# A change to a kernel

A Trainium2 kernel in raw Bass. Each change is traced through the code before it is run; then its result is given, and at the end why.

## The inputs

From the reference program:

~~~python
D_MODEL = 1024
BATCH = 1
SEQ = 512
DEPTH = 1
HEAD_DIM = 64
A_HEADS = 4
A_VDIM = 2 * HEAD_DIM
B_HEADS = 8
B_KV_HEADS = 2
B_GROUP = B_HEADS // B_KV_HEADS
A_OUT = A_HEADS * A_VDIM
B_OUT = B_HEADS * HEAD_DIM
D_MIX = A_OUT + B_OUT
A_QK = A_HEADS * 2 * HEAD_DIM
B_Q = B_HEADS * HEAD_DIM
B_KV = B_KV_HEADS * HEAD_DIM
SPLITS = (A_QK, A_QK, A_OUT, B_Q, B_KV, B_KV)
D_IN_PROJ = sum(SPLITS)
Q_BLOCK = 128
GRID_W = 64
ROPE_THETA = 10000.0
EPS = 1e-6
N_EXPERTS = 32
TOP_K = 4
D_EXPERT = 1024
SWIGLU_LIMIT = 7.0
SWIGLU_ALPHA = 1.702
MOE_BLOCK = 256
kernel_name = "hymba_diffattn_axialgqa_moe_encoder"
_drawn_inputs = setup_inputs
def setup_inputs(seed: int = 0) -> dict:
    key = jax.random.key(seed)
    ks = jax.random.split(key, 24)
    f = jnp.float32
    def nrm(k, shape, scale):
        return jax.random.normal(k, shape, f) * scale
    def gain(k, shape):
        return 1.0 + 0.02 * jax.random.normal(k, shape, f)
    L = DEPTH
    return {
        "x": jax.random.normal(ks[0], (BATCH, SEQ, D_MODEL), f),
        "norm1_g": gain(ks[1], (L, D_MODEL)),
        "w_in": nrm(ks[2], (L, D_MODEL, D_IN_PROJ), D_MODEL ** -0.5),
        "a_qnorm_g": gain(ks[3], (L, HEAD_DIM)),
        "a_knorm_g": gain(ks[4], (L, HEAD_DIM)),
        "a_lq1": nrm(ks[5], (L, HEAD_DIM), 0.1),
        "a_lk1": nrm(ks[6], (L, HEAD_DIM), 0.1),
        "a_lq2": nrm(ks[7], (L, HEAD_DIM), 0.1),
        "a_lk2": nrm(ks[8], (L, HEAD_DIM), 0.1),
        "a_subln_g": gain(ks[9], (L, A_VDIM)),
        "b_qnorm_g": gain(ks[10], (L, HEAD_DIM)),
        "b_knorm_g": gain(ks[11], (L, HEAD_DIM)),
        "w_out": nrm(ks[12], (L, D_MIX, D_MODEL), D_MIX ** -0.5),
        "norm2_g": gain(ks[13], (L, D_MODEL)),
        "router_w": nrm(ks[14], (L, D_MODEL, N_EXPERTS), D_MODEL ** -0.5),
        "router_b": nrm(ks[15], (L, N_EXPERTS), 0.01),
        "w_gate": nrm(ks[16], (L, N_EXPERTS, D_MODEL, D_EXPERT), D_MODEL ** -0.5),
        "b_gate": nrm(ks[17], (L, N_EXPERTS, D_EXPERT), 0.01),
        "w_up": nrm(ks[18], (L, N_EXPERTS, D_MODEL, D_EXPERT), D_MODEL ** -0.5),
        "b_up": nrm(ks[19], (L, N_EXPERTS, D_EXPERT), 0.01),
        "w_down": nrm(ks[20], (L, N_EXPERTS, D_EXPERT, D_MODEL), D_EXPERT ** -0.5),
        "b_down": nrm(ks[21], (L, N_EXPERTS, D_MODEL), 0.01),
    }
def setup_inputs(seed=0):
    import zlib
    import numpy as np
    out = dict(_drawn_inputs(seed))
    spreads = {}
    factors = {'a_lq1': 98.944,
     'b_qnorm_g': 8.0,
     'b_knorm_g': 6.511,
     'b_gate': 8.0,
     'b_up': 23.065,
     'b_down': 8.0,
     'a_knorm_g': 3.071,
     'router_b': 2.729}
    for name, (base, spread) in spreads.items():
        noise = np.random.default_rng([zlib.crc32(name.encode()), seed]).standard_normal(out[name].shape)
        drawn = base * np.exp(spread * noise) if base else spread * noise
        out[name] = __import__('jax').numpy.asarray(drawn.astype(out[name].dtype))
    for name, factor in factors.items():
        out[name] = (out[name] * factor).astype(out[name].dtype)
    return out
~~~

## The kernel

This version passes the check below. Parts that the changes do not touch are left out, as marked.

~~~python
from contextlib import ExitStack
import numpy as np
import concourse.bass as bass
from concourse import mybir
F32 = mybir.dt.float32
F32R = mybir.dt.float32r
I32 = mybir.dt.int32
U32 = mybir.dt.uint32
ALU = mybir.AluOpType
ACT = mybir.ActivationFunctionType
AX = mybir.AxisListType
P = 128
SEQ = 512
D = 1024
T = SEQ // P
C = D // P
HD = 64
NQK = 26
NCH = NQK // 2
VW = 640
WIN = 2304
PAIRS = 8
NU = T * PAIRS
EPS = 1e-6
LAM_INIT = 0.2
SCALE = HD ** -0.5
E = 32
TOPK = 4
SLOTS = 96
OVER = SEQ * TOPK // SLOTS
NB = E + OVER + 3
NX = NB - E
NTHR = (SEQ - 1) // SLOTS
FAR = 4096.0
LIMIT = 7.0
ALPHA = 1.702
HALF = D // 2
UNITS = 2 * C
RING = 4
ROWS = SEQ + SLOTS
K_ID, K_TRI, K_ONE, K_SLOT, K_BIDX, K_E32, K_THR, K_CUM, K_SPARE = (
    0, 128, 256, 384, 480, 480 + NX, 512 + NX, 520 + NX, 584 + NX)
K_HALF = K_SPARE + 1
K_W = K_HALF + 1
C_G1, C_G2, C_RW = 0, C, 2 * C
C_W = C_RW + C * E
V_GAIN, V_LAM, V_SUB = 0, 4 * HD, 8 * HD
V_W = V_SUB + 128
# ... lines 49 to 61 left out
    def freqs(dim):
        return np.float32(10000.0) ** (-(np.arange(0, dim, 2, dtype=np.float32) / np.float32(dim)))
# ... lines 64 to 78 left out
def encoder_layer(nc, x, w_in, w_out, w_gate, w_up, w_down, b_down, router_b,
                  consts, rope_c, slot_c, cols_c, bias_c, vecs_c, out, h2_rows):
    with ExitStack() as ctx:
        def sb(name, shape, dt=F32):
            return ctx.enter_context(nc.sbuf_tensor(name, shape, dt))
        def sem(name):
            return ctx.enter_context(nc.semaphore(name))
        bank = [ctx.enter_context(nc.psum_tensor(f"bank{i}", [P, 512], F32)) for i in range(8)]
        W = sb("weights", [P, 3 * C * D])
        w_in_sb = W[:, 0:C * WIN].rearrange("p (c n) -> p c n", c=C)
        wg = W[:, 0:C * D].rearrange("p (c n) -> p c n", c=C)
        wu = W[:, C * D:2 * C * D].rearrange("p (c n) -> p c n", c=C)
        wd = W[:, 2 * C * D:3 * C * D].rearrange("p (c n) -> p c n", c=C)
        w_out_sb = wd
        xres = sb("xres", [P, T, D])
        region2 = sb("region2", [P, T * D])
        xT = region2[:, :].rearrange("p (c s) -> p c s", c=C)
        o_nat = region2[:, :].rearrange("p (t d) -> p t d", t=T)
# ... lines 97 to 99 left out
        bd = W[0:E, 7 * D:8 * D]
        h2T = W[:, 8 * D:9 * D].rearrange("p (c s) -> p c s", c=C)
        oT = W[:, 9 * D:11 * D].rearrange("p (b c s) -> p b c s", b=2, c=C)
        GT = sb("GT", [E, P])
# ... lines 104 to 111 left out
        CS = C * SLOTS
# ... lines 113 to 115 left out
        def late(n, parts=P):
            taken[0] += n
            assert taken[0] <= NCH * SEQ
            return region4[0:parts, taken[0] - n:taken[0]]
# ... lines 120 to 126 left out
        tab_e = late(NB)
        tab_base = late(NB)
# ... lines 129 to 133 left out
        V = sb("V", [P, T, VW])
        v_flat = V[:, :, :].rearrange("p t n -> p (t n)")
        y_sb = v_flat[:, 0:D]
# ... lines 137 to 141 left out
        K = sb("K", [P, K_W])
# ... lines 143 to 156 left out
        subg = sb("subg", [P, 128])
# ... lines 158 to 165 left out
        M = sb("M", [P, T, E])
        R = sb("R", [P, T, E, 3])
# ... lines 168 to 174 left out
        ident = K[:, K_ID:K_ID + P]
# ... lines 176 to 185 left out
        wu_in = [sem(f"wu_in{j}") for j in range(C // 2)]
        wd_in = [sem(f"wd_in{j}") for j in range(C // 2)]
# ... lines 188 to 196 left out
        pT_tr, pT_act, pT_dve, pv_done, oA_out, oB_out, o_ready = (
            sem("pT_tr"), sem("pT_act"), sem("pT_dve"), sem("pv_done"), sem("oA_out"), sem("oB_out"), sem("o_ready"))
        oT_tr, oT_ready, op_done, res_ready = sem("oT_tr"), sem("oT_ready"), sem("op_done"), sem("res_ready")
        x1_ss, h2_ready, h2T_tr, h2T_ready = sem("x1_ss"), sem("h2_ready"), sem("h2T_tr"), sem("h2T_ready")
        h2_stored = sem("h2_stored")
        lg_done, lg_read, nv_ready, e4_ready, route_ready = (
            sem("lg_done"), sem("lg_read"), sem("nv_ready"), sem("e4_ready"), sem("route_ready"))
        rank_done, pos_ready, GT_tr, GT_ready, bd_done, acc_ready, acc_stored = (
            sem("rank_done"), sem("pos_ready"), sem("GT_tr"), sem("GT_ready"), sem("bd_done"), sem("acc_ready"),
            sem("acc_stored"))
        cnt_done, nbc_ready, cum_done, table_ready = (
            sem("cnt_done"), sem("nbc_ready"), sem("cum_done"), sem("table_ready"))
        zero_ready = sem("zero_ready")
# ... lines 210 to 220 left out
        NCONST = 4
        ORDER = [(t, g) for t in range(T) for g in ((0, 1, 3, 4, 2) if t < T - 2 else (0, 1, 3, 4))] + [(T - 2, 2), (T - 1, 2)]
        def before(t, g):
            return max(i + 1 for i, (_, h) in enumerate(ORDER[:ORDER.index((t, g))]) if h == g)
        EARLY = {1: 0, 5: 5, 7: 7}
        LATE = {1: 1, 2: 2, 3: 3, 4: 4, 5: 6, 7: 8}
        NEXT = {0: 9, 1: 10}
        STEPS = 11
        def steps_beside(n, late):
            t, p = divmod(n, PAIRS)
            if late:
                return [(t - 1, LATE[p])] if t >= 1 and p in LATE else []
            last = [(t - 2, NEXT[p])] if t >= 2 and p in NEXT else []
            return last + ([(t - 1, EARLY[p])] if t >= 1 and p in EARLY else [])
        h2_dram = h2_rows
        block = ctx.enter_context(nc.Block())
        def psum_pair(b, n):
            return [bank[b + i][:, 0:4 * n].rearrange("p (c s) -> p c s", c=4) for i in range(2)]
        gate_ps, up_ps, xt_ps = psum_pair(0, SLOTS), psum_pair(2, SLOTS), psum_pair(6, SLOTS)
        y_ps = [bank[4], bank[5]]
        slot_ps = bank[6][0:SLOTS, 4 * SLOTS:4 * SLOTS + 3]
        @block.sync
        def _(sp):
            for t in range(T):
                sp.dma_start(xres[:, t, :], x[t * P:(t + 1) * P, :]).then_inc(x_in[t], 16)
                if t == 0:
                    sp.dma_start(K[:, :], consts).then_inc(K_in, 16)
                    sp.dma_start(cols[:, :], cols_c).then_inc(cols_in, 16)
                    sp.dma_start(w_in_sb[:, 0, :], w_in[0:P, :]).then_inc(win_in[0], 16)
            for c in range(1, C):
                sp.dma_start(w_in_sb[:, c, :], w_in[c * P:(c + 1) * P, :]).then_inc(win_in[c], 16)
                if c == 2:
                    sp.dma_start(rope, rope_c).then_inc(const_in, 16)
                    sp.dma_start(vecs[:, :], vecs_c.to_broadcast((P, V_W))).then_inc(const_in, 16)
                    sp.dma_start(rb[:, :], router_b).then_inc(const_in, 16)
                    sp.dma_start(R[:, :, :, :].rearrange("p t e k -> p t (e k)"), slot_c).then_inc(const_in, 16)
            def load(dst, src, e, j, arrived):
                s = src[e, 2 * j * P:(2 * j + 2) * P, :] if isinstance(e, int) else \
                    src[bass.ds(e, 1), 2 * j * P:(2 * j + 2) * P, :].rearrange("a r n -> (a r) n")
                sp.dma_start(dst[:, 2 * j:2 * j + 2, :], s.rearrange("(c p) n -> p c n", p=P)).then_inc(arrived[j], 16)
            sp.wait_ge(proj_done, 5 * T)
            sp.dma_start(bd, b_down).then_inc(bd_in, 16)
            sp.wait_ge(qk_rope, T)
            sp.wait_ge(qkT_tr, 4 * T)
            sp.dma_start(w_out_sb, w_out.rearrange("(c p) n -> p c n", p=P)).then_inc(wout_in, 16)
            for j in range(3):
                load(wg, w_gate, 0, j, wg_in)
            sp.wait_ge(pv_done, NU)
            sp.dma_start(bias, bias_c).then_inc(bias_in, 16)
            for j in (2, 3):
                load(wu, w_up, 0, j, wu_in)
            sp.wait_ge(op_done, 2 * T)
            for j in range(C // 2):
                load(wd, w_down, 0, j, wd_in)
            load(wu, w_up, 0, 1, wu_in)
            sp.wait_ge(lg_done, T)
            load(wu, w_up, 0, 0, wu_in)
            sp.wait_ge(bd_done, 2 * T)
            load(wg, w_gate, 0, 3, wg_in)
            def gate_in(b, e):
                for j in range(C // 2):
                    sp.wait_ge(gate_used, (b - 1) * C + 2 * j + 2)
                    load(wg, w_gate, e, j, wg_in)
            def up_in(b, e):
                for j in range(C // 2):
                    sp.wait_ge(up_used, (b - 1) * C + 2 * j + 2)
                    load(wu, w_up, e, j, wu_in)
            def down_in(b, e):
                for j in range(C // 2):
                    sp.wait_ge(lo_ready, (b - 1) * UNITS + RING * j + RING)
                    load(wd, w_down, e, j, wd_in)
# ... lines 292 to 304 left out
        def _(pe):
# ... lines 306 to 315 left out
            def proj(t, g, c):
                n0, n1 = 512 * g, min(512 * g + 512, WIN)
                last = mm(bank[g][:, 0:n1 - n0], xT[:, c, t * P:(t + 1) * P], w_in_sb[:, c, n0:n1],
                          start=(c == 0), stop=(c == C - 1))
                if c == C - 1:
                    last.then_inc(proj_done, 1)
            def qk_transposes(t):
                pe.wait_ge(qk_rope, t + 1)
                for k in range(4):
                    w = 4 * t + k
                    pe.wait_ge(xT_ready, 2 * T)
                    if w >= 3:
                        pe.wait_ge(qkT_ready, w - 2)
                    for j in range(4 * k, min(4 * k + 4, NCH)):
                        last = tr(bank[5 + w % 3][:, (j % 4) * P:(j % 4 + 1) * P],
                                  qk[t % 2][:, 2 * j:2 * j + 2, :].rearrange("p a d -> p (a d)"), ident)
                    last.then_inc(qkT_tr, 1)
# ... lines 333 to 345 left out
            def scores(n):
                qt, p = divmod(n, PAIRS)
                if n >= 2:
                    pe.wait_ge(exp_done, 2 * n - 2)
                kc = 4 + p if p < 4 else 12
                qc = p if p < 4 else 8 + p - 4
                for m in range(2):
                    r = slice(HD * m, HD * m + HD)
                    last = mm(bank[2 * (n % 2) + m][:, :], qkT[r, qc, qt * P:(qt + 1) * P], qkT[r, kc, :],
                              start=True, stop=True)
                last.then_inc(sc_done, 1)
            def p_transposes(n):
# ... lines 358 to 364 left out
                else:
                    pe.wait_ge(exp_done, 2 * n + 2)
                    if n % PAIRS >= 5 or qt >= 1:
                        pe.wait_ge(pT_dve, 4 * qt + p - 4)
                for m in range(1 if p < 4 else 2):
                    for j in range(4):
                        last = tr(bank[4 + m][:, j * P:(j + 1) * P], prob[:, n % 3, m, j * P:(j + 1) * P], ident)
                last.then_inc(pT_tr, 1)
            def pv(n):
                qt, p = divmod(n, PAIRS)
                pe.wait_ge(pT_act, n + 1)
                o = bank[6][:, (n % 4) * P:(n % 4 + 1) * P]
                if p < 4:
                    if p >= 1:
                        pe.wait_ge(oA_out, 4 * qt + p)
                    elif qt >= 1:
                        pe.wait_ge(oB_out, 4 * qt)
                    for j in range(4):
                        last = mm(o, probT[:, n % 2, 0, j, :], V[:, j, p * P:(p + 1) * P], start=(j == 0), stop=(j == 3))
                else:
                    pe.wait_ge(pT_dve, 4 * qt + p - 3)
                    if p == 4:
                        pe.wait_ge(oA_out, 4 * qt + 4)
                    else:
                        pe.wait_ge(oB_out, 4 * qt + p - 4)
                    for m in range(2):
                        for j in range(4):
                            last = mm(o[:, m * HD:(m + 1) * HD], probT[:, n % 2, m, j, :],
                                      V[:, j, 512 + m * HD:512 + (m + 1) * HD], start=(j == 0), stop=(j == 3))
                last.then_inc(pv_done, 1)
            def after(t, k):
                b7 = bank[7]
                if k == 0:
                    pe.wait_ge(o_ready, t + 1)
                    if t == 0:
                        pe.wait_ge(qkT_ready, 4 * T)
                    else:
                        pe.wait_ge(acc_ready, 2 * t)
                elif k == 1:
                    pe.wait_ge(oT_ready, 2 * t + 1)
                if k < 2:
                    for j in range(4):
                        last = tr(b7[:, j * P:(j + 1) * P], o_nat[:, t, (4 * k + j) * P:(4 * k + j + 1) * P], ident)
                    last.then_inc(oT_tr, 1)
                elif k < 4:
                    pe.wait_ge(oT_ready, 2 * t + 2)
                    pe.wait_ge(wout_in, 16)
                    if k == 3:
                        pe.wait_ge(res_ready, 2 * t + 1)
                    for c in range(C):
                        last = mm(b7[:, :], oT[:, t % 2, c, :], w_out_sb[:, c, (k - 2) * 512:(k - 1) * 512],
                                  start=(c == 0), stop=(c == C - 1))
                    last.then_inc(op_done, 1)
                elif k < 6:
                    pe.wait_ge(h2_ready, t + 1)
                    if k == 4:
                        pe.wait_ge(res_ready, 2 * t + 2)
                    else:
                        pe.wait_ge(h2T_ready, 2 * t + 1)
                    for j in range(4):
                        last = tr(b7[:, j * P:(j + 1) * P], o_nat[:, t, (4 * (k - 4) + j) * P:(4 * (k - 4) + j + 1) * P], ident)
                    last.then_inc(h2T_tr, 1)
                elif k == 6:
                    pe.wait_ge(h2T_ready, 2 * t + 2)
                    for c in range(C):
                        mm(b7[:, 0:E], h2T[:, c, :], rw[:, c, :], start=(c == 0), stop=False)
                    pe.wait_ge(const_in, 16 * NCONST)
                    mm(b7[:, 0:E], K[0:1, K_ONE:K_ONE + P], rb[:, :], start=False, stop=True).then_inc(lg_done, 1)
                elif k == 7:
                    pe.wait_ge(route_ready, t + 1)
                    for s in range(t):
                        mm(b7[:, 0:E], K[:, K_ONE:K_ONE + P], M[:, s, :], start=(s == 0), stop=False)
                    mm(b7[:, 0:E], K[:, K_TRI:K_TRI + P], M[:, t, :], start=(t == 0), stop=True).then_inc(rank_done, 1)
                elif k == 8:
                    pe.wait_ge(pos_ready, t + 1)
                    tr(b7[0:E, P:2 * P], R[:, t, :, 1], ident).then_inc(GT_tr, 1)
                else:
                    pe.wait_ge(GT_ready, t + 1)
                    pe.wait_ge(bd_in, 16)
                    if k == 10:
                        pe.wait_ge(acc_ready, 2 * t + 1)
                    mm(b7[:, :], GT[:, :], bd[:, (k - 9) * 512:(k - 8) * 512], start=True, stop=True).then_inc(bd_done, 1)
            pe.wait_ge(qkT_ready, 4 * T)
            pe.wait_ge(proj_out, 5 * T)
            scores(0)
            scores(1)
            for n in range(NU):
                if n + 2 < NU:
# ... lines 453 to 455 left out
                p_transposes(n)
                if n >= 1:
                    pv(n - 1)
                for t, k in steps_beside(n, True):
                    after(t, k)
            pv(NU - 1)
            for k in (9, 10):
                after(T - 2, k)
            for k in range(8):
                after(T - 1, k)
            for t in range(T):
                last = mm(bank[4][0:E, 0:1], M[:, t, :], K[:, K_ONE:K_ONE + 1], start=(t == 0), stop=(t == T - 1))
            last.then_inc(cnt_done, 1)
            def slot_sums(b):
                pe.wait_ge(hot_ready, b + 1)
                if not isinstance(b, int) or b > 0:
                    pe.wait_ge(gidx_ready, b)
                for t in range(T):
                    last = mm(slot_ps, onehot[:, t, :], Rcur[:, t, :], start=(t == 0), stop=(t == T - 1))
                last.then_inc(slot_done, 1)
            def row_transposes(b):
                pe.wait_ge(gathered, 16 * (b + 1))
                if not isinstance(b, int) or b > 0:
                    pe.wait_ge(xg_ready, b)
                for c in range(C):
                    last = tr(xt_ps[c // 4][:, c % 4, :], xrow[0:SLOTS, c * P:(c + 1) * P], ident[0:SLOTS, 0:SLOTS])
                last.then_inc(xr_tr, 1)
            def product(w, arrived, xt, ps, used, b):
                for c in range(C):
                    if c % 2 == 0:
                        pe.wait_ge(arrived[c // 2], 16 * (b + 1))
                    for f in range(C):
                        last = mm(ps[f // 4][:, f % 4, :], w[:, c, f * P:(f + 1) * P], xt[:, c, :],
                                  start=(c == 0 and f % 4 == 0), stop=(c == C - 1), skip_group_check=True)
                    last.then_inc(used, 1)
            def gate(b):
                pe.wait_ge(xg_ready, b + 1)
                if not isinstance(b, int) or b > 0:
                    pe.wait_ge(g_read, b)
                product(wg, wg_in, xg, gate_ps, gate_used, b)
            def up(b):
                pe.wait_ge(xu_ready, b + 1)
                if not isinstance(b, int) or b > 0:
                    pe.wait_ge(u_read, b)
                product(wu, wu_in, xu, up_ps, up_used, b)
            def down(b):
                pe.wait_ge(mid_lo_ready, b + 1)
                if not isinstance(b, int) or b > 0:
                    pe.wait_ge(y_ready, b)
                for u in range(UNITS):
                    c, h = divmod(u, 2)
                    y = y_ps[h][0:SLOTS, :]
                    pe.wait_ge(lo_ready, UNITS * b + u + 1)
                    mm(y, mid_hi[:, c, :], w_hi[:, u % RING, :], start=(c == 0), stop=False)
                    mm(y, mid_hi[:, c, :], w_lo[:, u % RING, :], start=False, stop=False)
                    mm(y, mid_lo[:, c, :], w_hi[:, u % RING, :], start=False, stop=(c == C - 1)).then_inc(down_used, 1)
            slot_sums(0)
            pe.wait_ge(nbc_ready, 1)
            mm(bank[4][:, 0:2 * E], nbc[:, :], K[0:E, K_CUM:K_CUM + 2 * E], start=True, stop=True).then_inc(cum_done, 1)
            for k in range(8, STEPS):
                after(T - 1, k)
            pe.wait_ge(acc_ready, 2 * T)
            row_transposes(0)
            slot_sums(1)
            gate(0)
            row_transposes(1)
            slot_sums(2)
            up(0)
# ... lines 524 to 533 left out
        def _(act):
            A = nc.scalar.activation
            steps = [0]
            def link(ins):
                steps[0] += 1
                ins.then_inc(act_step, 1)
                act.wait_ge(act_step, steps[0])
            for t in range(T):
                act.wait_ge(x_in[t], 16)
                if t:
                    act.wait_ge(xss, t)
                A(xsq, xres[:, t, :], ACT.Square, accum_out=st[:, t:t + 1]).then_inc(xss, 1)
            act.wait_ge(lam_dot, 1)
            A(st[:, 10:12], st[:, 8:10], ACT.Exp).then_inc(lam_exp, 1)
# ... lines 548 to 568 left out
            def qkT_evacuate(t):
                for k in range(4):
                    act.wait_ge(qkT_tr, 4 * t + k + 1)
                    n = min(4, NCH - 4 * k)
                    A(qkT[:, 4 * k:4 * k + n, t * P:(t + 1) * P],
                      bank[5 + (4 * t + k) % 3][:, 0:n * P].rearrange("p (j s) -> p j s", j=n), ACT.Copy).then_inc(qkT_ready, 1)
# ... lines 575 to 580 left out
            def exps(n):
                act.wait_ge(max_ready, n + 1)
                if n >= 3:
                    act.wait_ge(pT_tr, n - 2)
                if n >= 4:
                    act.wait_ge(rcp_done, n - 3)
                for m in range(2):
                    A(prob[:, n % 3, m, :], bank[2 * (n % 2) + m][:, :], ACT.Exp, bias=nmx[:, n % 4, m:m + 1],
                      scale=SCALE, accum_out=rs[:, n % 4, m:m + 1]).then_inc(exp_done, 1)
            def pT_evacuate(n):
                act.wait_ge(pT_tr, n + 1)
                if n >= 2:
                    act.wait_ge(pv_done, n - 1)
                A(probT[:, n % 2, 0, :, :].rearrange("p j q -> p (j q)"), bank[4][:, :], ACT.Copy).then_inc(pT_act, 1)
            def oA_evacuate(n):
                qt, p = divmod(n, PAIRS)
                if p < 4:
                    act.wait_ge(pv_done, n + 1)
                    A(o_nat[:, qt, p * P:(p + 1) * P], bank[6][:, (n % 4) * P:(n % 4 + 1) * P], ACT.Copy).then_inc(oA_out, 1)
            def after(t, k):
                if k < 2:
                    act.wait_ge(oT_tr, 2 * t + k + 1)
                    if t >= 2:
                        act.wait_ge(op_done, 2 * (t - 1))
                    A(oT[:, t % 2, 4 * k:4 * k + 4, :].rearrange("p c s -> p (c s)"), bank[7][:, :], ACT.Copy).then_inc(oT_ready, 1)
                elif k == 3:
                    act.wait_ge(res_ready, 2 * t + 2)
                    if t:
                        act.wait_ge(lg_done, t)
                    A(h2T.rearrange("p c s -> p (c s)"), xres[:, t, :], ACT.Square, accum_out=st[:, 16 + t:17 + t]).then_inc(x1_ss, 1)
                elif k == 6:
                    act.wait_ge(nv_ready, t + 1)
                    A(e4[:, 0:4], v8[:, 0:4], ACT.Exp, bias=e4[:, 4:5], accum_out=e4[:, 5:6]).then_inc(e4_ready, 1)
                elif k == 8:
                    act.wait_ge(GT_tr, t + 1)
                    if t:
                        act.wait_ge(bd_done, 2 * t)
                    A(GT[:, :], bank[7][0:E, P:2 * P], ACT.Copy).then_inc(GT_ready, 1)
            exps(0)
            exps(1)
# ... lines 621 to 624 left out
                    after(t, k)
                pT_evacuate(n)
                if n >= 1:
                    oA_evacuate(n - 1)
                for t, k in steps_beside(n, True):
                    after(t, k)
            for k in range(STEPS):
                after(T - 1, k)
            def copy_xT(b):
                act.wait_ge(xg_ready, b + 1)
                if not isinstance(b, int) or b > 0:
                    act.wait_ge(up_used, C * b)
                A(xu, xg, ACT.Copy).then_inc(xu_ready, 1)
            def sigmoid(b):
                act.wait_ge(g_ready, b + 1)
                A(sig, gact, ACT.Sigmoid, scale=ALPHA).then_inc(sig_ready, 1)
            def high_parts(b, u0, u1):
                for u in range(u0, u1):
                    c, h = divmod(u, 2)
                    if u % RING == 0:
                        act.wait_ge(wd_in[u // RING], 16 * (b + 1))
                    if not isinstance(b, int) or b > 0 or u >= RING:
                        act.wait_ge(down_used, UNITS * b + u + 1 - RING)
                    A(w_hi[:, u % RING, :], wd[:, c, h * HALF:(h + 1) * HALF], ACT.Copy).then_inc(hi_ready, 1)
            def mid_high(b):
                act.wait_ge(mid_ready, b + 1)
                if not isinstance(b, int) or b > 0:
                    act.wait_ge(down_used, UNITS * b)
                A(mid_hi[:, :, :], mid, ACT.Copy).then_inc(mid_hi_ready, 1)
            def rows_out(b):
                act.wait_ge(down_used, UNITS * (b + 1))
                act.wait_ge(now_ready, b + 1)
                if isinstance(b, int) and b == 0:
                    act.wait_ge(acc_stored, 16 * (T + 1))
                else:
                    act.wait_ge(scattered, 16 * b)
                A(y_sb[0:SLOTS, 0:512], y_ps[0][0:SLOTS, :], ACT.Copy, scale=gnow[:, 0:1])
                A(y_sb[0:SLOTS, 512:D], y_ps[1][0:SLOTS, :], ACT.Copy, scale=gnow[:, 0:1]).then_inc(y_ready, 1)
            copy_xT(0)
            sigmoid(0)
# ... lines 665 to 679 left out
        def _(dve):
            v = nc.vector
            steps = [0]
            def link(ins):
                steps[0] += 1
                ins.then_inc(dve_step, 1)
                dve.wait_ge(dve_step, steps[0])
            asked = [0]
            def rms(out, ss, width):
                asked[0] += 1
                v.tensor_scalar(out, ss, 1.0 / width, EPS, ALU.mult, ALU.add).then_inc(mean_ready, 1)
                dve.wait_ge(root_ready, asked[0])
# ... lines 692 to 734 left out
            def row_max(n):
                dve.wait_ge(sc_done, n + 1)
                for m in range(2):
                    lastk = v.tensor_reduce(mx[:, n % 4, m:m + 1], bank[2 * (n % 2) + m][:, :], AX.X, ALU.max)
                link(lastk)
                v.tensor_scalar(nmx[:, n % 4, :], mx[:, n % 4, :], -SCALE, None, ALU.mult).then_inc(max_ready, 1)
            def combine(n):
                qt, p = divmod(n, PAIRS)
                dve.wait_ge(exp_done, 2 * n + 2)
                if p >= 4:
                    v.reciprocal(rr[:, n % 4, :], rs[:, n % 4, :]).then_inc(rcp_done, 1)
                    return
                v.reciprocal(rr[:, n % 4, :], rs[:, n % 4, :]).then_inc(rcp_done, 1)
                dve.wait_ge(rcp_done, n + 1)
                v.tensor_tensor(nla[:, n % 4:n % 4 + 1], rr[:, n % 4, 1:2], st[:, 12:13], ALU.mult)
                a, c = prob[:, n % 3, 0, :], prob[:, n % 3, 1, :]
                link(v.tensor_scalar(a, a, rr[:, n % 4, 0:1], None, ALU.mult))
                v.scalar_tensor_tensor(out=a, in0=c, scalar=nla[:, n % 4:n % 4 + 1], in1=a, op0=ALU.mult,
                                       op1=ALU.add).then_inc(comb_done, 1)
            def pT_evacuate(n):
                if n % PAIRS >= 4:
                    dve.wait_ge(pT_tr, n + 1)
                    if n >= 2:
                        dve.wait_ge(pv_done, n - 1)
                    v.tensor_copy(probT[:, n % 2, 1, :, :].rearrange("p j q -> p (j q)"), bank[5][:, :]).then_inc(pT_dve, 1)
            def oB_evacuate(n):
                qt, p = divmod(n, PAIRS)
                if p >= 4:
                    dve.wait_ge(pv_done, n + 1)
                    dve.wait_ge(rcp_done, n + 1)
                    v.tensor_tensor(o_nat[:, qt, 512:1024].rearrange("p (g j d) -> p g j d", g=2, j=4)[:, :, p - 4, :],
                                    bank[6][:, (n % 4) * P:(n % 4 + 1) * P].rearrange("p (m d) -> p m d", m=2),
                                    rr[:, n % 4, :].unsqueeze(2).to_broadcast((P, 2, HD)), ALU.mult).then_inc(oB_out, 1)
            def sub_norm(qt):
                dve.wait_ge(oA_out, 4 * qt + 4)
                o = o_nat[:, qt, 0:512].rearrange("p (h d) -> p h d", h=4)
                s3 = sq.rearrange("p (h d) -> p h d", h=4)
                link(v.tensor_tensor(s3, o, o, ALU.mult))
                link(v.tensor_reduce(sub[:, 0:4], s3, AX.X, ALU.add))
                rms(sub[:, 4:8], sub[:, 0:4], 128)
                link(v.tensor_tensor(o, o, sub[:, 4:8].unsqueeze(2).to_broadcast((P, 4, P)), ALU.mult))
                link(v.tensor_tensor(o, o, subg[:, :].unsqueeze(1).to_broadcast((P, 4, P)), ALU.mult))
            def after(t, k):
                b7 = bank[7]
                if k in (2, 3):
                    h = k - 2
                    dve.wait_ge(op_done, 2 * t + h + 1)
                    xx = xres[:, t, h * 512:(h + 1) * 512]
                    v.tensor_tensor(xx, b7[:, :], xx, ALU.add).then_inc(res_ready, 1)
                    if k == 3:
                        dve.wait_ge(x1_ss, t + 1)
                        rms(st[:, 20 + t:21 + t], st[:, 16 + t:17 + t], D)
                        dve.wait_ge(oT_tr, 2 * t + 2)
                        v.tensor_scalar(o_nat[:, t, :], xres[:, t, :], st[:, 20 + t:21 + t], None, ALU.mult).then_inc(h2_ready, 1)
                elif k in (4, 5):
                    h = k - 4
                    dve.wait_ge(h2T_tr, 2 * t + h + 1)
                    if t:
                        dve.wait_ge(lg_done, t)
                    v.tensor_tensor(h2T[:, 4 * h:4 * h + 4, :], b7[:, :].rearrange("p (c s) -> p c s", c=4),
                                    g2[:, 4 * h:4 * h + 4].unsqueeze(2).to_broadcast((P, 4, P)), ALU.mult).then_inc(h2T_ready, 1)
                elif k == 6:
                    dve.wait_ge(lg_done, t + 1)
                    link(v.tensor_copy(lg[:, :], b7[:, 0:E]))
                    link(v.max(v8[:, :], lg[:, :]))
                    v.tensor_scalar(e4[:, 4:5], v8[:, 0:1], -1.0, None, ALU.mult).then_inc(nv_ready, 1)
                    link(v.max_index(i8[:, :], v8[:, :], lg[:, :]))
                    link(v.tensor_copy(i8f[:, :], i8[:, :]))
                    link(v.tensor_tensor(oh4[:, :, :], K[:, K_E32:K_E32 + E].unsqueeze(1).to_broadcast((P, 4, E)),
                                         i8f[:, 0:4].unsqueeze(2).to_broadcast((P, 4, E)), ALU.is_equal))
                    v.tensor_reduce(M[:, t, :], oh4[:, :, :].rearrange("p j e -> p e j"), AX.X, ALU.add)
                    dve.wait_ge(e4_ready, t + 1)
                    link(v.reciprocal(e4[:, 6:7], e4[:, 5:6]))
                    link(v.tensor_scalar(g4[:, :], e4[:, 0:4], e4[:, 6:7], None, ALU.mult))
                    link(v.tensor_tensor(ohg[:, :, :], oh4[:, :, :], g4[:, :].unsqueeze(2).to_broadcast((P, 4, E)), ALU.mult))
                    v.tensor_reduce(R[:, t, :, 1], ohg[:, :, :].rearrange("p j e -> p e j"), AX.X, ALU.add).then_inc(route_ready, 1)
                elif k == 7:
                    dve.wait_ge(rank_done, t + 1)
                    v.scalar_tensor_tensor(out=pos[:, t, :], in0=M[:, t, :], scalar=-FAR, in1=b7[:, 0:E], op0=ALU.mult,
                                           op1=ALU.add).then_inc(pos_ready, 1)
                elif k in (9, 10):
                    h = k - 9
                    dve.wait_ge(bd_done, 2 * t + h + 1)
                    if h == 0:
                        dve.wait_ge(h2_ready, t + 1)
                    xx = xres[:, t, h * 512:(h + 1) * 512]
                    v.tensor_tensor(xx, b7[:, :], xx, ALU.add).then_inc(acc_ready, 1)
            row_max(0)
            row_max(1)
            combine(0)
            for n in range(NU):
                qt, p = divmod(n, PAIRS)
                if n + 2 < NU:
# ... lines 828 to 832 left out
                pT_evacuate(n)
                if n >= 1:
                    oB_evacuate(n - 1)
                    if (n - 1) % PAIRS == 4:
                        sub_norm(qt)
                    if (n - 1) % PAIRS == PAIRS - 1:
                        v.tensor_copy(sub[:, 0:1], sub[:, 4:5]).then_inc(o_ready, 1)
                        dve.wait_ge(oB_out, 4 * qt)
                for t, k in steps_beside(n, True):
                    after(t, k)
            oB_evacuate(NU - 1)
            dve.wait_ge(oB_out, 4 * T)
            v.tensor_copy(sub[:, 0:1], sub[:, 4:5]).then_inc(o_ready, 1)
            for k in (9, 10):
                after(T - 2, k)
            for k in range(8):
                after(T - 1, k)
            def mark_slots(b, e):
                if not isinstance(b, int) or b > 0:
                    dve.wait_ge(slot_done, b)
                bc = slice(b, b + 1) if isinstance(b, int) else bass.ds(b, 1)
                ec = slice(e, e + 1) if isinstance(e, int) else bass.ds(e, 1)
                v.tensor_scalar(slot_b[:, :], K[:, K_SLOT:K_SLOT + SLOTS], tab_base[:, bc], None, ALU.add).then_inc(idx_step, 1)
                v.tensor_copy(Rcur[:, :, :], R[:, :, ec, :].rearrange("p t a k -> p t (a k)"))
                dve.wait_ge(idx_step, 3 * b + 1)
                v.tensor_tensor(onehot[:, :, :], slot_b[:, :].unsqueeze(1).to_broadcast((P, T, SLOTS)),
                                pos[:, :, ec].to_broadcast((P, T, SLOTS)), ALU.is_equal).then_inc(hot_ready, 1)
            def slot_info(b):
                bc = slice(b, b + 1) if isinstance(b, int) else bass.ds(b, 1)
                dve.wait_ge(slot_done, b + 1)
                if not isinstance(b, int) or b > 0:
                    dve.wait_ge(gathered, 16 * b)
                v.tensor_copy(si[:, 0:3], slot_ps).then_inc(idx_step, 1)
                dve.wait_ge(idx_step, 3 * b + 2)
                v.tensor_copy(gtab[:, bc], si[:, 1:2])
                v.scalar_tensor_tensor(out=si[:, 3:4], in0=si[:, 2:3], scalar=K[0:SLOTS, K_SPARE:K_SPARE + 1], in1=si[:, 0:1],
                                       op0=ALU.mult, op1=ALU.subtract).then_inc(idx_step, 1)
                dve.wait_ge(idx_step, 3 * b + 3)
                v.scalar_tensor_tensor(out=stab[:, bc], in0=si[:, 3:4], scalar=-1.0, in1=K[0:SLOTS, K_SPARE:K_SPARE + 1],
                                       op0=ALU.mult, op1=ALU.add)
                v.tensor_copy(gidx[:, :], si[:, 0:1]).then_inc(gidx_ready, 1)
            def gained(b):
                dve.wait_ge(xr_tr, b + 1)
                dve.wait_ge(slot_done, b + 2)
                if not isinstance(b, int) or b > 0:
                    dve.wait_ge(gate_used, C * b)
                    dve.wait_ge(xu_ready, b)
                v.tensor_tensor(xg[:, 0:4, :], xt_ps[0], g2[:, 0:4].unsqueeze(2).to_broadcast((P, 4, SLOTS)), ALU.mult)
                v.tensor_tensor(xg[:, 4:8, :], xt_ps[1], g2[:, 4:8].unsqueeze(2).to_broadcast((P, 4, SLOTS)),
                                ALU.mult).then_inc(xg_ready, 1)
# ... lines 883 to 899 left out
            def middle(b):
# ... lines 901 to 908 left out
                dve.wait_ge(g_ready, b + 1)
                v.scalar_tensor_tensor(out=uact, in0=uact, scalar=1.0, in1=gact, op0=ALU.add, op1=ALU.mult).then_inc(u_step, 1)
                dve.wait_ge(u_step, 2 * b + 2)
                dve.wait_ge(sig_ready, b + 1)
# ... lines 913 to 915 left out
            def mid_low(b):
                dve.wait_ge(mid_hi_ready, b + 1)
                v.tensor_tensor(mid_lo[:, :, :], mid, mid_hi[:, :, :].bitcast(F32), ALU.subtract).then_inc(mid_lo_ready, 1)
            def low_parts(b, u0, u1):
                for u in range(u0, u1):
                    c, h = divmod(u, 2)
                    dve.wait_ge(hi_ready, UNITS * b + u + 1)
                    v.tensor_tensor(w_lo[:, u % RING, :], wd[:, c, h * HALF:(h + 1) * HALF],
                                    w_hi[:, u % RING, :].bitcast(F32), ALU.subtract).then_inc(lo_ready, 1)
            def now(b):
                bc = slice(b, b + 1) if isinstance(b, int) else bass.ds(b, 1)
                if not isinstance(b, int) or b > 0:
                    dve.wait_ge(scattered, 16 * b)
                v.tensor_copy(gnow[:, :], gtab[:, bc])
                v.tensor_copy(sidx[:, :], stab[:, bc]).then_inc(now_ready, 1)
            link(v.memset(tab_base[:, 0:E], 0.0))
            link(v.tensor_copy(tab_e[:, 0:E], K[:, K_E32:K_E32 + E]))
            v.memset(y_sb[0:SLOTS, :], 0.0).then_inc(zero_ready, 1)
            dve.wait_ge(pos_ready, T)
            mark_slots(0, 0)
            slot_info(0)
            mark_slots(1, 1)
            dve.wait_ge(cnt_done, 1)
            link(v.tensor_copy(cnt[:, 0:1], bank[4][0:E, 0:1]))
# ... lines 940 to 987 left out
            def root(a, n):
                asked[0] += 1
                pool.wait_ge(mean_ready, asked[0])
                half = K[:, K_HALF:K_HALF + 1]
                nc.gpsimd.tensor_tensor(a, a, half if n == 1 else half.to_broadcast((P, n)), ALU.pow).then_inc(root_ready, 1)
# ... lines 993 to 1008 left out
            def gather(b):
                pool.wait_ge(gidx_ready, b + 1)
                if not isinstance(b, int) or b > 0:
                    pool.wait_ge(xr_tr, b)
                pool.sem_inc(pool_turn, 1)
                pool.wait_ge(h2_stored, 16 * T)
                nc.gpsimd.indirect_dma_start(
                    out=xrow[0:SLOTS, :], out_offset=None, in_=h2_dram,
                    in_offset=bass.IndirectOffsetOnAxis(ap=gidx[:, 0:1], axis=0)).then_inc(gathered, 16)
            def scatter(b):
                pool.wait_ge(y_ready, b + 1)
                if not isinstance(b, int) or b > 0:
                    pool.wait_ge(scattered, 16 * b)
                pool.sem_inc(pool_turn, 1)
                pool.wait_ge(acc_stored, 16 * (T + 1))
                nc.gpsimd.indirect_dma_start(
                    out=out, out_offset=bass.IndirectOffsetOnAxis(ap=sidx[:, 0:1], axis=0), in_=y_sb[0:SLOTS, :],
                    in_offset=None, compute_op=ALU.add).then_inc(scattered, 16)
# ... lines 1027 to 1039 left out
def kernel(x, norm1_g, w_in, a_qnorm_g, a_knorm_g, a_lq1, a_lk1, a_lq2, a_lk2, a_subln_g, b_qnorm_g, b_knorm_g,
# ... lines 1041 to 1044 left out
    def per_partition(a):
        a = np.asarray(a)[0]
        return np.moveaxis(a.reshape(-1, C, P), 2, 0).transpose(0, 2, 1).reshape(P, -1)
# ... lines 1048 to 1060 left out
    aps = [nc.dram_tensor(n, a.shape, mybir.dt.from_np(a.dtype), kind="ExternalInput").ap() for n, a in arrays.items()]
    out = nc.dram_tensor("out_rows", (ROWS, D), F32, kind="ExternalOutput").ap()
    h2_rows = nc.dram_tensor("h2_rows", (SEQ, D), F32, kind="Internal").ap()
# ... lines 1064 to 1068 left out
~~~

## The check

Each version is built for the chip and then run in the instruction-level simulator with its race detector on. The run must end, and the outputs must be finite and agree with the reference within bounds. A version can fail by a data race, a semaphore race, a deadlock, NaN or inf, wrong values, a read of memory that it has not written, or a refusal by the build. The simulator fills memory that was never written with NaN and refuses most reads of bytes that still belong to an earlier tile. The race detector takes semaphore waits and drains, with what follows from them, as order. Queue order serves between TensorE's matmuls and transposes, except in the row-tile case below; on another engine it does not order a compute instruction's write after an earlier compute instruction's read, whatever the distance. It also counts as data races, when nothing orders them, two engines on one PSUM bank and 32-partition quadrant, reads included; two matmuls from different row tiles of one tiling mode into one bank and quadrant; and two Pool instructions in which different Q7 cores both read or both write the same 16 partitions, the cores being counted from each operand's start partition. A wait on an engine's compute instruction covers its earlier compute instructions. Most reads of SBUF or PSUM bytes last written under another tensor's name are refused, padding included.

## Change 1, to the kernel above

~~~diff
--- before.py
+++ after.py
@@ -226,12 +226,19 @@
         LATE = {1: 1, 2: 2, 3: 3, 4: 4, 5: 6, 7: 8}
         NEXT = {0: 9, 1: 10}
         STEPS = 11
+        TAIL = [(T - 2, 9), (T - 2, 10), (T - 1, 1), (T - 1, 3), (T - 1, 4), (T - 1, 5), (T - 1, 6)]
         def steps_beside(n, late):
             t, p = divmod(n, PAIRS)
+            if n == NU - 2:
+                return [(T - 1, 2 if late else 0)]
             if late:
                 return [(t - 1, LATE[p])] if t >= 1 and p in LATE else []
             last = [(t - 2, NEXT[p])] if t >= 2 and p in NEXT else []
             return last + ([(t - 1, EARLY[p])] if t >= 1 and p in EARLY else [])
+        def h2_bank(t, k):
+            return bank[7] if t < T - 1 or k == 4 else bank[3]
+        def bd_bank(t, k):
+            return bank[7] if t < T - 1 else bank[2 + k - 9]
         h2_dram = h2_rows
         block = ctx.enter_context(nc.Block())
         def psum_pair(b, n):
@@ -270,13 +277,15 @@
             for j in (2, 3):
                 load(wu, w_up, 0, j, wu_in)
             sp.wait_ge(op_done, 2 * T)
-            for j in range(C // 2):
+            load(wu, w_up, 0, 1, wu_in)
+            for j in (0, 1):
                 load(wd, w_down, 0, j, wd_in)
-            load(wu, w_up, 0, 1, wu_in)
             sp.wait_ge(lg_done, T)
             load(wu, w_up, 0, 0, wu_in)
             sp.wait_ge(bd_done, 2 * T)
             load(wg, w_gate, 0, 3, wg_in)
+            for j in (2, 3):
+                load(wd, w_down, 0, j, wd_in)
             def gate_in(b, e):
                 for j in range(C // 2):
                     sp.wait_ge(gate_used, (b - 1) * C + 2 * j + 2)
@@ -395,17 +404,28 @@
             def after(t, k):
                 b7 = bank[7]
                 if k == 0:
-                    pe.wait_ge(o_ready, t + 1)
+                    pe.wait_ge(o_ready, 2 * t + 1)
                     if t == 0:
                         pe.wait_ge(qkT_ready, 4 * T)
+                    elif t < T - 1:
+                        pe.wait_ge(acc_ready, 2 * t)
                     else:
-                        pe.wait_ge(acc_ready, 2 * t)
+                        pe.wait_ge(nv_ready, t)
                 elif k == 1:
+                    pe.wait_ge(o_ready, 2 * t + 2)
                     pe.wait_ge(oT_ready, 2 * t + 1)
                 if k < 2:
                     for j in range(4):
                         last = tr(b7[:, j * P:(j + 1) * P], o_nat[:, t, (4 * k + j) * P:(4 * k + j + 1) * P], ident)
                     last.then_inc(oT_tr, 1)
+                elif k < 4 and t == T - 1:
+                    pe.wait_ge(oT_ready, 2 * t + k - 1)
+                    for h in range(2):
+                        for c in range(4 * (k - 2), 4 * (k - 2) + 4):
+                            last = mm(bank[h][:, :], oT[:, t % 2, c, :], w_out_sb[:, c, h * 512:(h + 1) * 512],
+                                      start=(c == 0), stop=(c == C - 1))
+                        if k == 3:
+                            last.then_inc(op_done, 1)
                 elif k < 4:
                     pe.wait_ge(oT_ready, 2 * t + 2)
                     pe.wait_ge(wout_in, 16)
@@ -419,10 +439,10 @@
                     pe.wait_ge(h2_ready, t + 1)
                     if k == 4:
                         pe.wait_ge(res_ready, 2 * t + 2)
-                    else:
+                    elif t < T - 1:
                         pe.wait_ge(h2T_ready, 2 * t + 1)
                     for j in range(4):
-                        last = tr(b7[:, j * P:(j + 1) * P], o_nat[:, t, (4 * (k - 4) + j) * P:(4 * (k - 4) + j + 1) * P], ident)
+                        last = tr(h2_bank(t, k)[:, j * P:(j + 1) * P], o_nat[:, t, (4 * (k - 4) + j) * P:(4 * (k - 4) + j + 1) * P], ident)
                     last.then_inc(h2T_tr, 1)
                 elif k == 6:
                     pe.wait_ge(h2T_ready, 2 * t + 2)
@@ -431,9 +451,10 @@
                     pe.wait_ge(const_in, 16 * NCONST)
                     mm(b7[:, 0:E], K[0:1, K_ONE:K_ONE + P], rb[:, :], start=False, stop=True).then_inc(lg_done, 1)
                 elif k == 7:
-                    pe.wait_ge(route_ready, t + 1)
+                    pe.wait_ge(nv_ready, t + 1)
                     for s in range(t):
                         mm(b7[:, 0:E], K[:, K_ONE:K_ONE + P], M[:, s, :], start=(s == 0), stop=False)
+                    pe.wait_ge(route_ready, t + 1)
                     mm(b7[:, 0:E], K[:, K_TRI:K_TRI + P], M[:, t, :], start=(t == 0), stop=True).then_inc(rank_done, 1)
                 elif k == 8:
                     pe.wait_ge(pos_ready, t + 1)
@@ -441,9 +462,9 @@
                 else:
                     pe.wait_ge(GT_ready, t + 1)
                     pe.wait_ge(bd_in, 16)
-                    if k == 10:
+                    if k == 10 and t < T - 1:
                         pe.wait_ge(acc_ready, 2 * t + 1)
-                    mm(b7[:, :], GT[:, :], bd[:, (k - 9) * 512:(k - 8) * 512], start=True, stop=True).then_inc(bd_done, 1)
+                    mm(bd_bank(t, k)[:, :], GT[:, :], bd[:, (k - 9) * 512:(k - 8) * 512], start=True, stop=True).then_inc(bd_done, 1)
             pe.wait_ge(qkT_ready, 4 * T)
             pe.wait_ge(proj_out, 5 * T)
             scores(0)
@@ -459,10 +480,9 @@
                 for t, k in steps_beside(n, True):
                     after(t, k)
             pv(NU - 1)
-            for k in (9, 10):
-                after(T - 2, k)
-            for k in range(8):
-                after(T - 1, k)
+            for t, k in TAIL:
+                after(t, k)
+            after(T - 1, 7)
             for t in range(T):
                 last = mm(bank[4][0:E, 0:1], M[:, t, :], K[:, K_ONE:K_ONE + 1], start=(t == 0), stop=(t == T - 1))
             last.then_inc(cnt_done, 1)
@@ -495,7 +515,9 @@
                 product(wg, wg_in, xg, gate_ps, gate_used, b)
             def up(b):
                 pe.wait_ge(xu_ready, b + 1)
-                if not isinstance(b, int) or b > 0:
+                if isinstance(b, int) and b == 0:
+                    pe.wait_ge(acc_ready, 2 * T)
+                else:
                     pe.wait_ge(u_read, b)
                 product(wu, wu_in, xu, up_ps, up_used, b)
             def down(b):
@@ -514,7 +536,6 @@
             mm(bank[4][:, 0:2 * E], nbc[:, :], K[0:E, K_CUM:K_CUM + 2 * E], start=True, stop=True).then_inc(cum_done, 1)
             for k in range(8, STEPS):
                 after(T - 1, k)
-            pe.wait_ge(acc_ready, 2 * T)
             row_transposes(0)
             slot_sums(1)
             gate(0)
@@ -600,7 +621,7 @@
             def after(t, k):
                 if k < 2:
                     act.wait_ge(oT_tr, 2 * t + k + 1)
-                    if t >= 2:
+                    if t >= 2 and k == 0:
                         act.wait_ge(op_done, 2 * (t - 1))
                     A(oT[:, t % 2, 4 * k:4 * k + 4, :].rearrange("p c s -> p (c s)"), bank[7][:, :], ACT.Copy).then_inc(oT_ready, 1)
                 elif k == 3:
@@ -628,7 +649,9 @@
                     oA_evacuate(n - 1)
                 for t, k in steps_beside(n, True):
                     after(t, k)
-            for k in range(STEPS):
+            for t, k in TAIL:
+                after(t, k)
+            for k in range(7, STEPS):
                 after(T - 1, k)
             def copy_xT(b):
                 act.wait_ge(xg_ready, b + 1)
@@ -773,14 +796,16 @@
                 link(v.tensor_reduce(sub[:, 0:4], s3, AX.X, ALU.add))
                 rms(sub[:, 4:8], sub[:, 0:4], 128)
                 link(v.tensor_tensor(o, o, sub[:, 4:8].unsqueeze(2).to_broadcast((P, 4, P)), ALU.mult))
-                link(v.tensor_tensor(o, o, subg[:, :].unsqueeze(1).to_broadcast((P, 4, P)), ALU.mult))
+                v.tensor_tensor(o, o, subg[:, :].unsqueeze(1).to_broadcast((P, 4, P)), ALU.mult).then_inc(o_ready, 1)
             def after(t, k):
                 b7 = bank[7]
                 if k in (2, 3):
-                    h = k - 2
-                    dve.wait_ge(op_done, 2 * t + h + 1)
-                    xx = xres[:, t, h * 512:(h + 1) * 512]
-                    v.tensor_tensor(xx, b7[:, :], xx, ALU.add).then_inc(res_ready, 1)
+                    if t == T - 1 and k == 2:
+                        return
+                    for h in (0, 1) if t == T - 1 else (k - 2,):
+                        dve.wait_ge(op_done, 2 * t + h + 1)
+                        xx = xres[:, t, h * 512:(h + 1) * 512]
+                        v.tensor_tensor(xx, (bank[h] if t == T - 1 else b7)[:, :], xx, ALU.add).then_inc(res_ready, 1)
                     if k == 3:
                         dve.wait_ge(x1_ss, t + 1)
                         rms(st[:, 20 + t:21 + t], st[:, 16 + t:17 + t], D)
@@ -791,7 +816,7 @@
                     dve.wait_ge(h2T_tr, 2 * t + h + 1)
                     if t:
                         dve.wait_ge(lg_done, t)
-                    v.tensor_tensor(h2T[:, 4 * h:4 * h + 4, :], b7[:, :].rearrange("p (c s) -> p c s", c=4),
+                    v.tensor_tensor(h2T[:, 4 * h:4 * h + 4, :], h2_bank(t, k)[:, :].rearrange("p (c s) -> p c s", c=4),
                                     g2[:, 4 * h:4 * h + 4].unsqueeze(2).to_broadcast((P, 4, P)), ALU.mult).then_inc(h2T_ready, 1)
                 elif k == 6:
                     dve.wait_ge(lg_done, t + 1)
@@ -818,7 +843,7 @@
                     if h == 0:
                         dve.wait_ge(h2_ready, t + 1)
                     xx = xres[:, t, h * 512:(h + 1) * 512]
-                    v.tensor_tensor(xx, b7[:, :], xx, ALU.add).then_inc(acc_ready, 1)
+                    v.tensor_tensor(xx, bd_bank(t, k)[:, :], xx, ALU.add).then_inc(acc_ready, 1)
             row_max(0)
             row_max(1)
             combine(0)
@@ -836,17 +861,20 @@
                     if (n - 1) % PAIRS == 4:
                         sub_norm(qt)
                     if (n - 1) % PAIRS == PAIRS - 1:
+                        dve.wait_ge(oB_out, 4 * qt)
                         v.tensor_copy(sub[:, 0:1], sub[:, 4:5]).then_inc(o_ready, 1)
-                        dve.wait_ge(oB_out, 4 * qt)
                 for t, k in steps_beside(n, True):
                     after(t, k)
             oB_evacuate(NU - 1)
             dve.wait_ge(oB_out, 4 * T)
             v.tensor_copy(sub[:, 0:1], sub[:, 4:5]).then_inc(o_ready, 1)
-            for k in (9, 10):
-                after(T - 2, k)
-            for k in range(8):
-                after(T - 1, k)
+            for t, k in TAIL[:-1]:
+                after(t, k)
+            link(v.memset(tab_base[:, 0:E], 0.0))
+            link(v.tensor_copy(tab_e[:, 0:E], K[:, K_E32:K_E32 + E]))
+            v.memset(y_sb[0:SLOTS, :], 0.0).then_inc(zero_ready, 1)
+            after(T - 1, 6)
+            after(T - 1, 7)
             def mark_slots(b, e):
                 if not isinstance(b, int) or b > 0:
                     dve.wait_ge(slot_done, b)
@@ -928,9 +956,6 @@
                     dve.wait_ge(scattered, 16 * b)
                 v.tensor_copy(gnow[:, :], gtab[:, bc])
                 v.tensor_copy(sidx[:, :], stab[:, bc]).then_inc(now_ready, 1)
-            link(v.memset(tab_base[:, 0:E], 0.0))
-            link(v.tensor_copy(tab_e[:, 0:E], K[:, K_E32:K_E32 + E]))
-            v.memset(y_sb[0:SLOTS, :], 0.0).then_inc(zero_ready, 1)
             dve.wait_ge(pos_ready, T)
             mark_slots(0, 0)
             slot_info(0)
~~~

### Trace

1. The hunks, in order.
   - Step tables: adds `TAIL`, the special case `n == NU - 2`, `h2_bank` (bank 7 or 3) and `bd_bank` (bank 7, or 2/3 for the last block).
   - sync: reorders the `wu` j=1 and `wd` loads; `wd` j=2,3 move behind `bd_done`.
   - PE `after`: new `o_ready` counts. For t=3, k=0 waits on `nv_ready` instead of `acc_ready`, and k=2,3 accumulate into banks 0 and 1. k=5 uses bank 3, k=7 has split waits, and k=9/10 use banks 2/3.
   - PE tail: runs `TAIL`, then (3,7). `up(0)` takes over the `acc_ready, 2 * T` wait, which is removed before `row_transposes(0)`.
   - ACT: the `op_done` wait is kept only for k=0; the tail runs `TAIL`.
   - DVE: `sub_norm` increments `o_ready`; residual adds read banks 0/1; the second `o_ready` moves after the `oB_out` wait; three setup writes (`tab_base`, `tab_e`, `y_sb`) move earlier.

2. Schedule of block t=3, with T=4, NU=32, PAIRS=8. At n=30 (p=6) the old function returned nothing, since 6 is in none of the tables. So the new early (3,0) and late (3,2) displace no step. n=29 still gives (2,5) and (2,6), and n=31 gives (2,7) and (2,8). `TAIL` is (2,9), (2,10), (3,1), (3,3), (3,4), (3,5), (3,6). Every step of t=3 runs once on PE.

3. Do the `o_ready` counts agree? Each block now increments twice: once at the end of `sub_norm(qt)`, once after all of its `oB_evacuate` calls. For t=0, k=0 wants 1 and k=1 wants 2. For t=3 they want 7 and 8. DVE reaches 7 in `sub_norm(3)` at n=29 and 8 right after `oB_evacuate(31)`. Both increments come from one engine in a fixed order, so the counts match. k=0 needs only columns 0:512, which `sub_norm` finished.

4. Can (3,0) at n=30 hang? It needs `o_ready` 7 (DVE n=29) and `nv_ready` 3 (DVE in (2,6), n=29). (2,6) needs `lg_done` 3, issued by PE late at n=29. ACT then waits for `oT_tr` 7 and `op_done` 4, which are already due. PE's late (3,2) waits `oT_ready` 7, which ACT supplies in its early step at n=30. No cycle appears on the printed lines.

5. Is bank 7 free for (3,0)? Its previous contents are the logits of (2,6). DVE copies them through `link(v.tensor_copy(lg[:, :], b7[:, 0:E]))` before `nv_ready` is raised, so the wait `nv_ready, t` with t=3 covers that read. At n=31, (2,7) writes bank 7 again; PE has already waited `oT_ready` 7 in (3,2), so ACT's read is over.

6. Are banks 0 and 1 free for (3,2)? Their last contents are the scores of n=30. `p_transposes(30)` executes `pe.wait_ge(exp_done, 2 * n + 2)`, i.e. 62, covering both exponentials. `row_max(30)` reads before `max_ready`, which those exponentials wait on. The two groups stay in separate banks: c=0..3 go in with k=2 and c=4..7 with k=3, so neither `start` clears the other's written bits. The dropped `wout_in` wait was already performed by t=0.

7. Now the bank-7 sequence in PE's `TAIL`. For (2,9): `GT_ready` 3, then a matmul into `bd_bank(2,9)`. Since 2 < T-1, this is bank 7. For (2,10): `if k == 10 and t < T - 1: pe.wait_ge(acc_ready, 2 * t + 1)`, so 5; DVE has then read the first half, and the matmul refills bank 7 and raises `bd_done` to 6.

8. The next PE step is (3,1). Its waits are `pe.wait_ge(o_ready, 2 * t + 2)`, value 8, and `pe.wait_ge(oT_ready, 2 * t + 1)`, value 7. It then runs `tr(b7[:, j * P:(j + 1) * P], ...)` for j=0..3, overwriting all 512 columns of bank 7. Who reads the (2,10) result first? DVE, in k=10: `dve.wait_ge(bd_done, 2 * t + h + 1)`, i.e. 6, then `v.tensor_tensor(xx, bd_bank(t, k)[:, :], xx, ALU.add).then_inc(acc_ready, 1)`, which raises `acc_ready` to 6.

9. Does either wait in (3,1) imply `acc_ready` 6? The DVE text is `oB_evacuate(NU - 1)`, then the `o_ready` increment to 8, and only afterwards `for t, k in TAIL[:-1]`. So `o_ready` 8 precedes both additions of block 2. In fact, PE's wait for `acc_ready` 5 already implies that `o_ready` is 8, so that wait is met on arrival. `oT_ready` 7 was met at n=30. The old code had `pe.wait_ge(acc_ready, 2 * t)` = 6 in (3,0), executed after (2,10); the change replaced it by `nv_ready` because (3,0) moved ahead, and gave (3,1) nothing in its place.

10. Could another path order them? Between the (2,10) matmul and the transposes PE executes only those two waits. DVE's read cannot start until that matmul completes, while PE goes straight on into the same bank. The Trainium skill's PSUM page says TensorE writes and VectorE reads in one bank and quadrant at the same time are a collision, that the hardware does not arbitrate, and that banks must be guarded by semaphore. ACT's (3,1) waits only `oT_tr` 8, raised by those transposes, and reads bank 7 too, possibly beside DVE. The read of (2,10) and the write of (3,1) are therefore unordered on every schedule.

11. Remaining places. (3,3) waits `oT_ready` 8, so bank 7 is evacuated before (3,4), which also waits `res_ready` 8. Bank 3 for (3,5) was last read for the scores of n=31, covered by `exp_done` 64 in `p_transposes(31)`. (3,7) may start on `nv_ready` 4: the older `M` rows precede it on DVE, and the new row still waits `route_ready`.

12. sync: the `wu` j=1 load covers 10D..12D, overlapping `oT` buffer 1, last read under `op_done` 8. `wd` j=2,3 after `bd_done` 8 need nothing from later products. `y_sb` is zeroed after `pv_done` 32 was waited by `oB_evacuate(31)`. `gate(0)` takes banks 0/1 after `res_ready` 8, and `up(0)` takes 2/3 after `acc_ready` 8. ACT's dropped `op_done` wait for k=1 is covered by k=0 on the same engine. These close.

13. Weighing: counts, loads and the new banks hold, and no hang or illegal operand shows on the printed lines. One fault remains, certain to be reported: the transposes of (3,1) overwrite bank 7 with no wait on DVE's read of the (2,10) product. Lost values would follow, but the detector should meet the unordered pair first. The forecast is a data race on PSUM bank 7.

Verdict before the run: it fails with a data race (chance of passing: 4 in 100).

### Result

The version failed with a data race.

~~~text
PsumBankConflict: PSUM bank conflict (core 0): DVE READ(bank7) and the earlier PE WRITE(bank7) both use PSUM bank 7, partitions 0-31, and nothing orders them: the earlier instruction is PE instruction #846 and engine DVE is only synchronized with PE instructions through #842.
Prior Instruction I-1499 :  PE Matmult out=[dt.float32@bank7_set+384:[[512, 128], [1, 128]]] in=[dt.float32@K_set:[[610, 128], [1, 128]], dt.float32@region2_set+3968:[[4096, 128], [1, 128]]] start_tensor_calc=True stop_tensor_calc=True is_transpose=True tile_size=(128, 128) tile_position=(0, 0)  update:S[oT_tr]++1
Current Instruction I-3461 : DVE TensorTensor wait:S[bd_done]>=6 out=[dt.float32@xres_set+2560:[[4096, 128], [1, 512]]] in=[dt.float32@bank7_set:[[512, 128], [1, 512]], dt.float32@xres_set+2560:[[4096, 128], [1, 512]]] op=AluOpType.add  update:S[acc_ready]++1
~~~

## Trying a fix

Steps 8 to 10 found this. I-1499, at region2+3968, is the last transpose of (3,1); I-3461, waiting `bd_done` 6 and writing xres+2560, is the second addition of block 2. The repair makes (3,1) wait for `acc_ready` 6, leaving the early (3,0) untouched.

~~~diff
--- before.py
+++ after.py
@@ -414,4 +414,6 @@
                 elif k == 1:
                     pe.wait_ge(o_ready, 2 * t + 2)
+                    if t == T - 1:
+                        pe.wait_ge(acc_ready, 2 * t)
                     pe.wait_ge(oT_ready, 2 * t + 1)
                 if k < 2:
~~~

`acc_ready` 6 is raised by the addition that reads bank 7, so the four transposes then follow that read. DVE reaches it on `bd_done` 6, which PE raises just before, and `h2_ready` 3, so no cycle arises. No count changes. The remaining risk is a fault further on that the first report hid, in banks 2 and 3 or behind left-out lines; the printed waits there appear to close. Chance of passing: 88 in 100.

The patched version passed the check.

The run confirms that the wait for `acc_ready` 6 orders the transposes of (3, 1) after the read that the message named, and that the simulator meets no further fault; the patched version was not run on a chip. The patch cures the fault and gives up only the overlap of those transposes with block 2's second addition. The early (3, 0) and (3, 2) stay.

## Why change 1 failed

The deciding rule is on the Trainium skill's PSUM page: the hardware neither arbitrates nor stalls between two engines on one bank and quadrant, so a semaphore has to order them. Before the change, `pe.wait_ge(acc_ready, 2 * t)` in k=0, which ran after (2, 10), put all of block 3's writes to the bank behind block 2's last read of it. A chip could raise a collision or add transposed data into `xres` (not run).

The trace in hindsight. The forecast of a data race on PSUM bank 7 was right, and steps 8 to 10 decided it. Step 4 rested partly on the left-out loop lines when it found no cycle on the printed lines; the patched version passing settles that doubt, and those of steps 5, 6, 11 and 12 about the other banks and loads, for the simulator. Step 10's second possibility, ACT's (3, 1) read of bank 7 beside DVE, is not named by the message; the same wait orders it, because ACT needs `oT_tr` 8.

To carry over. When a step that carried a bank's release wait is moved ahead of that bank's last reader, check that the first write left behind that reader is still ordered after the read, by a wait on the reader's own semaphore or on something that follows from it.
